# A change to a kernel

A Trainium2 kernel in raw Bass. Each change is traced through the code before it is run; then its result is given, and at the end why.

## The inputs

From the reference program:

~~~python
D_MODEL = 1024
BATCH = 1
SEQ = 1024
DEPTH = 1
RET_HEADS = 8
RET_QK = 64
RET_V = 64
RET_WIDTH = RET_HEADS * RET_V
DIFF_HEADS = 4
DIFF_QK = 64
DIFF_V = 2 * DIFF_QK
DIFF_WIDTH = DIFF_HEADS * DIFF_V
MIX_WIDTH = RET_WIDTH + DIFF_WIDTH
W_RQ = RET_HEADS * RET_QK
W_RK = RET_HEADS * RET_QK
W_RV = RET_WIDTH
W_RG = RET_WIDTH
W_DQ = DIFF_HEADS * 2 * DIFF_QK
W_DK = DIFF_HEADS * 2 * DIFF_QK
W_DV = DIFF_WIDTH
IN_WIDTH = W_RQ + W_RK + W_RV + W_RG + W_DQ + W_DK + W_DV
IN_SPLITS = (W_RQ, W_RQ + W_RK, W_RQ + W_RK + W_RV, W_RQ + W_RK + W_RV + W_RG,
             W_RQ + W_RK + W_RV + W_RG + W_DQ, W_RQ + W_RK + W_RV + W_RG + W_DQ + W_DK)
CHUNK = 128
Q_BLOCK = 128
ROPE_BASE = 10000.0
SUBLN_EPS = 1e-5
LN_EPS = 1e-5
N_EXPERTS = 16
N_GROUPS = 4
EXPERTS_PER_GROUP = N_EXPERTS // N_GROUPS
TOP_K = 2
D_EXPERT = 512
ALPHA = (2 * DEPTH) ** 0.25
BETA = (8 * DEPTH) ** -0.25
N_MOD = 6
kernel_name = 'hybrid_retention_diffattn_moe_deepnorm_adaln'
~~~

The reference program's inputs, by name, type and shape:

~~~text
x: float32 [1, 1024, 1024]
c: float32 [1, 1024]
w_ada: float32 [1, 1024, 6144]
b_ada: float32 [1, 6144]
w_in: float32 [1, 1024, 3584]
w_out: float32 [1, 1024, 1024]
lambda_q1: float32 [1, 64]
lambda_k1: float32 [1, 64]
lambda_q2: float32 [1, 64]
lambda_k2: float32 [1, 64]
diff_subln: float32 [1, 128]
ln_mix_g: float32 [1, 1024]
ln_mix_b: float32 [1, 1024]
ln_ffn_g: float32 [1, 1024]
ln_ffn_b: float32 [1, 1024]
router_w: float32 [1024, 16]
router_b: float32 [16]
w_gate: float32 [1, 16, 1024, 512]
w_up: float32 [1, 16, 1024, 512]
w_down: float32 [1, 16, 512, 1024]
~~~

## The kernel

This version passes the check below. Parts that the changes do not touch are left out, as marked.

~~~python
import math
from contextlib import ExitStack
import concourse.bass as bass
from concourse import mybir
P = 128
D = 1024
S = 1024
NT = S // P
KC = D // P
H = 512
RET_H, DH = 8, 64
PAIRS = RET_H // 2
DIFF_H = 4
NE, NG, EPG = 16, 4, 4
DE = 512
FK = DE // P
MAX_TILES = (2 * S + NE * (P - 1)) // P
IDX_TILES = MAX_TILES + 1
assert IDX_TILES == 1 << 5 and P == 1 << 7
ALPHA = 2.0 ** 0.25
EPS = 1e-5
NEG = -1e30
BIG = 8192.0
LAMBDA_INIT = 0.8 - 0.6 * math.exp(0.0)
CONST_PARTS = [("ident", P), ("causal", P), ("neg_mask", P), ("before", P), ("cos", NT * 32), ("sin", NT * 32),
               ("v_decay", RET_H), ("q_decay", RET_H), ("chunk_decay", PAIRS), ("lower", EPG * EPG), ("steps", NT - 1)]
CONST_AT = {}
# ... lines 28 to 31 left out
CONST_W = _at
RING = 3
RQ, RK, RV, RG, DQ, DK, DV = range(7)
BLOCKS = [("ada", 0), ("ada", 1), ("ada", 2), ("ada", 3), ("in", RQ), ("in", RK), ("ada", 6), ("in", RV), ("ada", 7),
          ("in", RG), ("ada", 8), ("in", DV), ("ada", 9), ("in", DQ), ("ada", 4), ("in", DK), ("ada", 5), ("ada", 10),
          ("ada", 11), ("out", 0), ("out", 1)]
ADA_ORDER = [b for k, b in BLOCKS if k == "ada"]
PROJ_ORDER = [b for k, b in BLOCKS if k == "in"]
def slot_use(kind, b):
    n = BLOCKS.index((kind, b))
    return n % RING, n // RING + 1
def build(nc, x, c, w_ada, b_ada, w_in, w_out, lq1, lk1, lq2, lk2, subln, mix_g, mix_b, ffn_g, ffn_b, router_w,
          router_b, w_gate, w_up, w_down, consts, token_ids, out):
    f32, i32 = mybir.dt.float32, mybir.dt.int32
    ALU, ACT, AX = mybir.AluOpType, mybir.ActivationFunctionType, mybir.AxisListType
    z_rows = nc.dram_tensor("z_rows", (S, D), f32)
    slot_ids = nc.dram_tensor("slot_ids", (IDX_TILES * P, 1), i32)
    y_rows = nc.dram_tensor("y_rows", (MAX_TILES * P, D), f32)
# ... lines 50 to 54 left out
    with ExitStack() as ctx:
        def sb(name, shape, dt=f32):
            return ctx.enter_context(nc.sbuf_tensor(name, shape, dt))
        def sem(name):
            return ctx.enter_context(nc.semaphore(name))
        ring = [sb(f"ring{i}", [P, KC, H]) for i in range(RING)]
        A = sb("region_a", [P, 8192])
        B = sb("region_b", [P, 8192])
        C = sb("region_c", [P, 8192])
        M = sb("region_m", [P, 8192])
        V = sb("region_v", [P, 4096])
# ... lines 66 to 72 left out
        ts_i = sb("ts_i", [1, NE + 1], i32)
        def const(name):
            a, b = CONST_AT[name]
            return cst[:, a:b]
        ident = const("ident")
        cos_t = const("cos").rearrange("p (t a) -> p t a", t=NT)
        sin_t = const("sin").rearrange("p (t a) -> p t a", t=NT)
        hT = A[:].rearrange("p (k s) -> p k s", k=KC)
        probs = A[:, 0:4096].rearrange("p (b c n) -> p b c n", b=2, c=2)
        aT = A[:, 4096:6144].rearrange("p (b n) -> p b n", b=2)
        x1 = A[:].rearrange("p (t d) -> p t d", t=NT)
        xn = B[:].rearrange("p (t d) -> p t d", t=NT)
        rqT = B[:, 0:4096].rearrange("p (c s) -> p c s", c=PAIRS)
        rkT = B[:, 4096:8192].rearrange("p (c s) -> p c s", c=PAIRS)
        dqT, dkT = rqT, rkT
        rk = C[:, 0:4096].rearrange("p (t n) -> p t n", t=NT)
        vs = C[:, 4096:8192].rearrange("p (t n) -> p t n", t=NT)
        g1b = C[:, 0:1024]
        xr = C[:, 1024:3072].rearrange("p (b d) -> p b d", b=2)
        u = C[:, 3072:5120].rearrange("p (b d) -> p b d", b=2)
        z = C[:, 5120:7168].rearrange("p (b d) -> p b d", b=2)
        mixT = C[:, 7168:8192].rearrange("p (k n) -> p k n", k=KC)
        xg = C[:, 0:1024]
        hgT = C[:, 1024:2048].rearrange("p (k n) -> p k n", k=KC)
        sg = C[:, 2048:2560]
        he = C[:, 2560:3072]
        heT = C[:, 3072:3584].rearrange("p (k n) -> p k n", k=FK)
        yb = C[:, 3584:4608]
# ... lines 101 to 118 left out
        def cols(a, n):
            return small[:, a:a + n]
# ... lines 121 to 143 left out
        psum = ctx.enter_context(nc.psum_tensor("psum", [P, 8, H], f32))
        def bank(i):
            return psum[:, i, :]
        def bank2(i):
            return psum[:, i:i + 2, :].rearrange("p b n -> p (b n)")
# ... lines 149 to 163 left out
        hT_dve, proj_done, rot_ready, rotT_done = (
            sem("hT_dve"), sem("proj_done"), sem("rot_ready"), sem("rotT_done"))
        rotT_stored, rs_done, rp_ready, ro_done = (
            sem("rotT_stored"), sem("rs_done"), sem("rp_ready"), sem("ro_done"))
        ro_free, kv_done, state_ready, rvar_ready = (
            sem("ro_free"), sem("kv_done"), sem("state_ready"), sem("rvar_ready"))
# ... lines 170 to 195 left out
        y_out, yg_free, fvar, fstd = (
            sem("y_out"), sem("yg_free"), sem("fvar"), sem("fstd"))
        frstd, fn_ready, ffn_in, dve_step = (
            sem("frstd"), sem("fn_ready"), sem("ffn_in"), sem("dve_step"))
        pool_step = (
            sem("pool_step"))
        av_free = sem("av_free")
        y_zeroed = sem("y_zeroed")
        passed = sem("passed")
        x_in = [sem(f"x_in{i}") for i in range(NT)]
        proj_free = [sem(f"proj_free{i}") for i in range(2)]
        s_done = [sem(f"s_done{i}") for i in range(2)]
        exp_done = [sem(f"exp_done{i}") for i in range(2)]
        xr_in = [sem(f"xr_in{i}") for i in range(2)]
        z_out = [sem(f"z_out{i}") for i in range(2)]
        w_ready = [[sem(f"w_ready{q}{j}") for j in range(3)] for q in range(2)]
        y_in = [[sem(f"y_in{b}{j}") for j in range(2)] for b in range(2)]
        out_done = [sem(f"out_done{i}") for i in range(2)]
        block = ctx.enter_context(nc.Block())
# ... lines 215 to 217 left out
        def bc(ap, shape, at):
            for d in at:
                ap = ap.unsqueeze(d)
            return ap.broadcast_to(shape)
        def wait_nonzero(engine, semaphore, count):
            if count > 0:
                engine.wait_ge(semaphore, count)
        def keys(qb):
            return (qb + 1) * P
        def mod_bank(b):
            return bank(2 if b in (0, 1, 2, 3, 6, 7, 8, 9, 4) else 7)
        def used_up(kind, b):
            if kind == "ada":
                return mod_done, ADA_ORDER.index(b) + 1
            if kind == "in":
                return proj_done, NT * (PROJ_ORDER.index(b) + 1)
            return o_done, NT
        @block.sync
        def _(sp):
            for n, (kind, b) in enumerate(BLOCKS):
                s, _ = slot_use(kind, b)
                if n >= RING:
# ... lines 240 to 242 left out
            def load_expert(e, q):
                gate = w_gate[0][bass.ds(e, 1)].rearrange("o (k p) n -> p (o k) n", p=P)
                up = w_up[0][bass.ds(e, 1)].rearrange("o (k p) n -> p (o k) n", p=P)
                down = w_down[0][bass.ds(e, 1)].rearrange("o (k p) n -> p (o k) n", p=P)
                for j, src in enumerate((gate, up, down)):
                    sp.dma_start(exp_w[q][j], src).then_inc(w_ready[q][j], 16)
            sp.wait_ge(mod_done, len(ADA_ORDER))
            sp.wait_ge(s_done[1], NT * DIFF_H)
            load_expert(0, 0)
            sp.wait_ge(o_done, NT)
# ... lines 253 to 260 left out
        def _(pool):
            pool.dma_start(craw, c.rearrange("o (p k) -> (o p) k", k=KC)).then_inc(small_in, 16)
            pool.dma_start(cst[:], consts).then_inc(consts_in, 16)
            pool.dma_start(b12[:], b_ada[0].rearrange("(b n) -> b n", n=H)).then_inc(small_in, 16)
            for i, v in enumerate((lq1, lk1, lq2, lk2)):
                pool.dma_start(lamv[:, i, :], v[0].partition_broadcast(P)).then_inc(small_in, 16)
            pool.dma_start(subg[:], subln[0].partition_broadcast(P)).then_inc(small_in, 16)
            pool.dma_start(rw[:], router_w.rearrange("(k p) e -> p k e", p=P)).then_inc(small_in, 16)
            pool.dma_start(router_bc[:], router_b.partition_broadcast(P)).then_inc(small_in, 16)
            pool.memset(g2b[:], 0.0).then_inc(pool_step, 1)
            pool.wait_ge(pool_step, 1)
            for g in range(NE, MAX_TILES):
                pool.dma_start(y_rows.ap()[g * P:(g + 1) * P, :], g2b[:]).then_inc(y_zeroed, 16)
            pool.wait_ge(av_done, NT * DIFF_H)
            pool.dma_start(ln_g, mix_g[0].partition_broadcast(P)).then_inc(ln_in, 16)
            pool.dma_start(ln_b, mix_b[0].partition_broadcast(P)).then_inc(ln_in, 16)
            pool.wait_ge(ln_in, 32)
            for t in range(NT):
                pool.wait_ge(un_ready, t + 1)
                pool.tensor_tensor(x1[:, t], u[:, t % 2], ln_g, ALU.mult).then_inc(pool_step, 1)
                pool.wait_ge(pool_step, t + 2)
                pool.tensor_tensor(x1[:, t], x1[:, t], ln_b, ALU.add).then_inc(x1_ready, 1)
            pool.wait_ge(x1_ready, NT)
# ... lines 284 to 311 left out
            def final_affine(t):
                pool.wait_ge(fn_ready, t + 1)
                pool.tensor_tensor(fin[:, t % 2, 0], fin[:, t % 2, 0], ln_g, ALU.mult).then_inc(pool_step, 1)
                pool.wait_ge(pool_step, NT + 2 * t + 2)
                if t >= 2:
                    pool.wait_ge(out_done[t % 2], 16 * (t // 2))
                pool.tensor_tensor(fin[:, t % 2, 1], fin[:, t % 2, 0], ln_b, ALU.add).then_inc(pool_step, 1)
                pool.wait_ge(pool_step, NT + 2 * t + 3)
                pool.dma_start(out_v[:, t], fin[:, t % 2, 1]).then_inc(out_done[t % 2], 16)
# ... lines 321 to 335 left out
        def _(act):
# ... lines 337 to 346 left out
            for t in range(NT):
                act.wait_ge(turned, 2 * t + 1)
                for k in range(4):
                    last = nc.scalar.activation(hT[:, k, t * P:(t + 1) * P], bank((2 * t) % 4)[:, k * P:(k + 1) * P],
                                                ACT.Identity, scale=modcol[:, 1, k:k + 1], bias=modcol[:, 0, k:k + 1])
                last.then_inc(hT_act, 1)
            for i in range(2 * NT):
                t = i % NT
                act.wait_ge(rotT_done, i + 1)
                nc.scalar.activation((rqT, rkT)[i // NT][:, :, t * P:(t + 1) * P],
                                     bank(3 + i % 2).rearrange("p (c n) -> p c n", c=PAIRS), ACT.Copy
                                     ).then_inc(rotT_stored, 1)
            def from_projection(g, dst, func=ACT.Copy, scale=1.0):
                act.wait_ge(proj_done, g + 1)
                nc.scalar.activation(dst, bank(g % 2), func, scale=scale).then_inc(proj_free[g % 2], 1)
            for t in range(NT):
                from_projection(3 * NT + t, ret_out[:, t], ACT.Silu)
            for n in range(NT):
                from_projection(4 * NT + n, dv[:, n])
                act.wait_ge(rvar_ready, n + 1)
                nc.scalar.activation(hstd, hvar, ACT.Sqrt, bias=eps_c, scale=1.0 / DH).then_inc(rstd_ready, 1)
            for b, (dst, scale) in enumerate(((dqT, DH ** -0.5), (dkT, 1.0))):
                for j in range(NT):
                    from_projection((5 + b) * NT + j, dst[:, j // 2, (j % 2) * H:(j % 2 + 1) * H], scale=scale)
            def exps(i):
                for q in range(2):
                    act.wait_ge(max_ready, 2 * i + q + 1)
                    if i >= 2:
                        act.wait_ge(aT_done, i - 1)
                    nc.scalar.activation(probs[:, i % 2, q, 0:keys(i // DIFF_H)], bank2(2 * q)[:, 0:keys(i // DIFF_H)],
                                         ACT.Exp, bias=negmax[:, i % 2, q:q + 1], accum_out=zsum[:, i % 2, q:q + 1]
                                         ).then_inc(exp_done[q], 1)
            exps(0)
            for i in range(NT * DIFF_H):
                if i + 1 < NT * DIFF_H:
                    exps(i + 1)
                act.wait_ge(aT_done, i + 1)
                if i >= 2:
                    act.wait_ge(av_done, i - 1)
                nc.scalar.activation(aT[:, i % 2, 0:keys(i // DIFF_H)], bank2(4)[:, 0:keys(i // DIFF_H)], ACT.Copy
                                     ).then_inc(aT_stored, 1)
            act.wait_ge(ssq_ready, NT)
            nc.scalar.activation(ssq, ssq, ACT.Sqrt, bias=eps_c, scale=1.0 / P).then_inc(rms_std, 1)
            def mixed(t):
                b = t % 2
                if t == 0:
                    for n in range(2):
                        act.dma_start(xr[:, n], x_v[:, n]).then_inc(xr_in[n], 16)
                elif t + 1 < NT:
                    wait_nonzero(act, ovar, t)
                    act.dma_start(xr[:, (t + 1) % 2], x_v[:, t + 1]).then_inc(xr_in[(t + 1) % 2], 16)
                act.wait_ge(mixT_done, t + 1)
                wait_nonzero(act, o_done, t)
                nc.scalar.activation(mixT, bank2(0).rearrange("p (k n) -> p k n", k=KC), ACT.Copy).then_inc(mixT_stored, 1)
                act.wait_ge(ovar, t + 1)
                nc.scalar.activation(l_std[:, b:b + 1], aggr[:, b, 1:2], ACT.Sqrt, bias=eps_c).then_inc(ostd, 1)
                act.wait_ge(orstd, t + 1)
                nc.scalar.activation(u[:, b], u[:, b], ACT.Identity, scale=l_rstd[:, b:b + 1], bias=l_nb[:, b:b + 1]
                                     ).then_inc(un_ready, 1)
            def routed(t):
                b = t % 2
                act.wait_ge(zvar, t + 1)
                nc.scalar.activation(z_std[:, b:b + 1], z_aggr[:, b, 1:2], ACT.Sqrt, bias=eps_c).then_inc(zstd, 1)
                act.wait_ge(zrstd, t + 1)
                if t >= 2:
                    act.wait_ge(z_out[b], 16 * (t // 2))
                    act.wait_ge(zT_done, t - 1)
                nc.scalar.activation(z[:, b], x1[:, t], ACT.Identity, scale=z_rstd[:, b:b + 1], bias=z_nb[:, b:b + 1]
                                     ).then_inc(z_ready, 1)
                act.wait_ge(z_ready, t + 1)
                act.dma_start(z_rows.ap()[t * P:(t + 1) * P, :], z[:, b]).then_inc(z_out[b], 16)
                act.wait_ge(zT_done, t + 1)
                wait_nonzero(act, logits_done, t)
                for k in range(4):
                    last = nc.scalar.activation(h2T[:, k], bank(4)[:, k * P:(k + 1) * P], ACT.Identity,
                                                scale=modcol[:, 3, k:k + 1], bias=modcol[:, 2, k:k + 1])
                last.then_inc(h2_act, 1)
            for t in range(NT + 1):
                if t < NT:
                    mixed(t)
                if t >= 1:
                    routed(t - 1)
            act.wait_ge(lmax_ready, 1)
            nc.scalar.activation(r_exp, r_exp, ACT.Exp).then_inc(lexp_done, 1)
            act.wait_ge(starts_ready, 1)
            total = act.value_load(ts_i[0:1, NE:NE + 1], min_val=NE, max_val=MAX_TILES)
            def modulate_gathered():
                for k in range(KC):
                    last = nc.scalar.activation(hgT[:, k], bank2(2)[:, k * P:(k + 1) * P], ACT.Identity,
                                                scale=modcol[:, 3, k:k + 1], bias=modcol[:, 2, k:k + 1])
                last.then_inc(hg_stored, 1)
            act.sem_inc(silu_done, 1)
# ... lines 439 to 449 left out
            for t in range(NT):
# ... lines 451 to 454 left out
                if t >= 2:
                    act.wait_ge(pool_step, NT + 2 * (t - 2) + 3)
                nc.scalar.activation(fin[:, b, 0], x1[:, t], ACT.Identity, scale=l_rstd[:, b:b + 1],
                                     bias=l_nb[:, b:b + 1]).then_inc(fn_ready, 1)
        @block.vector
        def _(dve):
            steps = [0]
            def link(ins):
                steps[0] += 1
                ins.then_inc(dve_step, 1)
                dve.wait_ge(dve_step, steps[0])
            def mark(ins):
                steps[0] += 1
                ins.then_inc(dve_step, 1)
            def wait_marks():
                dve.wait_ge(dve_step, steps[0])
            def statistics(src, st, ag, ready):
                mark(nc.vector.bn_stats(st[:, 0:6], src[:, 0:H]))
                mark(nc.vector.bn_stats(st[:, 6:12], src[:, H:D]))
                wait_marks()
                nc.vector.bn_aggr(ag, st.rearrange("p (s n) -> p s n", s=2)).then_inc(ready, 1)
            def invert(sd, ag, rs, nb, ready):
                link(nc.vector.reciprocal(rs, sd))
                nc.vector.tensor_scalar(nb, ag[:, 0:1], rs, -1.0, ALU.mult, ALU.mult).then_inc(ready, 1)
# ... lines 479 to 494 left out
            def ada_sum(b):
                s, uses = slot_use("ada", b)
                w = ring[s]
                dve.wait_ge(slot_loaded[s], 16 * uses)
                link(nc.vector.tensor_scalar(w[:, 0, :], w[:, 0, :], cond[:, 0:1], None, ALU.mult))
                for k in range(1, KC):
                    ins = nc.vector.scalar_tensor_tensor(out=w[:, 0, :], in0=w[:, k, :], scalar=cond[:, k:k + 1],
                                                         in1=w[:, 0, :], op0=ALU.mult, op1=ALU.add)
                    if k < KC - 1:
                        link(ins)
                ins.then_inc(ada_summed, 1)
            def mod_store(b):
                dve.wait_ge(mod_done, ADA_ORDER.index(b) + 1)
                vec, half = b // 2, b % 2
                if vec in (2, 5):
                    dst = (g1b if vec == 2 else g2b[:, :])[:, half * H:(half + 1) * H]
                    nc.vector.tensor_copy(dst, mod_bank(b)).then_inc(mod_stored, 1)
                else:
                    at, one = {0: (0, 0.0), 1: (1, 1.0), 3: (2, 0.0), 4: (3, 1.0)}[vec]
                    nc.vector.tensor_scalar(modcol[:, at, half * 4:half * 4 + 4], mod_bank(b)[:, 0:4], one, None,
                                            ALU.add).then_inc(mod_stored, 1)
# ... lines 516 to 535 left out
            for i in range(2 * NT):
                t = i % NT
                dve.wait_ge(proj_done, i + 1)
                v = bank(i % 2).rearrange("p (h a d) -> p h a d", h=RET_H, a=2)
                ta = t1.rearrange("p (h a d) -> p h a d", h=RET_H, a=2)
# ... lines 541 to 545 left out
                mark(nc.vector.tensor_tensor(tb[:, :, 0], v[:, :, 1], sin_b, ALU.mult))
                nc.vector.tensor_tensor(tb[:, :, 1], v[:, :, 0], sin_b, ALU.mult).then_inc(proj_free[i % 2], 1)
                wait_marks()
                dve.wait_ge(proj_free[i % 2], i // 2 + 1)
                if 2 <= i < NT:
                    dve.wait_ge(rotT_done, i - 1)
                dst = (qrot[:, t % 2] if i < NT else rk[:, t]).rearrange("p (h a d) -> p h a d", h=RET_H, a=2)
                mark(nc.vector.tensor_tensor(dst[:, :, 0], ta[:, :, 0], tb[:, :, 0], ALU.subtract))
                nc.vector.tensor_tensor(dst[:, :, 1], ta[:, :, 1], tb[:, :, 1], ALU.add).then_inc(rot_ready, 1)
            ada_sum(6)
            for t in range(NT):
                g = 2 * NT + t
                dve.wait_ge(proj_done, g + 1)
                nc.vector.tensor_tensor(vs[:, t].rearrange("p (h d) -> p h d", h=RET_H),
                                        bank(g % 2).rearrange("p (h d) -> p h d", h=RET_H),
                                        bc(const("v_decay"), [P, RET_H, DH], (2,)), ALU.mult
                                        ).then_inc(proj_free[g % 2], 1)
                if t == 4:
                    mod_store(6)
# ... lines 565 to 569 left out
            for n in range(NT):
                dve.wait_ge(rs_done, n + 1)
                wait_nonzero(dve, ro_done, n)
                mark(nc.vector.tensor_tensor(pm[:, 0], bank(3).rearrange("p (c n) -> p c n", c=PAIRS),
                                             bc(const("causal"), [P, PAIRS, P], (1,)), ALU.mult))
                nc.vector.tensor_tensor(pm[:, 1], bank(4).rearrange("p (c n) -> p c n", c=PAIRS),
                                        bc(const("causal"), [P, PAIRS, P], (1,)), ALU.mult).then_inc(rp_ready, 1)
                if n == 4:
                    mod_store(8)
                dve.wait_ge(ro_done, n + 1)
                o = t1.rearrange("p (c r d) -> p c r d", c=PAIRS, r=2)
                oh = t1.rearrange("p (h d) -> p h d", h=RET_H)
# ... lines 582 to 607 left out
                link(nc.vector.reciprocal(hstd, hstd))
                link(nc.vector.tensor_tensor(xc, xc, bc(hstd, [P, RET_H, DH], (2,)), ALU.mult))
                if n == 0:
                    dve.wait_ge(proj_free[0], 4 * NT // 2)
                    dve.wait_ge(proj_free[1], 4 * NT // 2)
                mark(nc.vector.tensor_tensor(ret_out[:, n], t2, ret_out[:, n], ALU.mult))
            for b in (9, 4, 5, 10):
# ... lines 615 to 618 left out
            def maxima(i):
                for q in range(2):
                    dve.wait_ge(s_done[q], i + 1)
                    nc.vector.tensor_reduce(negmax[:, i % 2, q:q + 1], bank2(2 * q)[:, 0:keys(i // DIFF_H)], AX.X, ALU.max,
                                            negate=True).then_inc(max_ready, 1)
            def combine(i):
                b, qb, h = i % 2, i // DIFF_H, i % DIFF_H
                dve.wait_ge(exp_done[0], i + 1)
                dve.wait_ge(exp_done[1], i + 1)
                link(nc.vector.reciprocal(zinv[:, b], zsum[:, b]))
                mark(nc.vector.tensor_copy(r1[:, qb % 2, h:h + 1], zinv[:, b, 0:1]))
                link(nc.vector.scalar_tensor_tensor(out=zinv[:, b, 1:2], in0=zinv[:, b, 1:2], scalar=zsum[:, b, 0:1],
                                                    in1=nlam, op0=ALU.mult, op1=ALU.mult))
                nc.vector.scalar_tensor_tensor(out=probs[:, b, 0, 0:keys(qb)], in0=probs[:, b, 1, 0:keys(qb)],
                                               scalar=zinv[:, b, 1:2], in1=probs[:, b, 0, 0:keys(qb)],
                                               op0=ALU.mult, op1=ALU.add).then_inc(a_ready, 1)
            def heads_out(qb):
                dve.wait_ge(av_done, DIFF_H * (qb + 1))
                o = dif_out[:, qb].rearrange("p (h e) -> p h e", h=DIFF_H)
                nc.vector.tensor_tensor(o, bank(6).rearrange("p (h e) -> p h e", h=DIFF_H),
                                        bc(r1[:, qb % 2], [P, DIFF_H, P], (2,)), ALU.mult).then_inc(av_free, 1)
                dve.wait_ge(av_free, qb + 1)
                link(nc.vector.tensor_tensor(sqt.rearrange("p (h e) -> p h e", h=DIFF_H), o, o, ALU.mult))
                nc.vector.tensor_reduce(ssq[:, qb * DIFF_H:(qb + 1) * DIFF_H], sqt.rearrange("p (h e) -> p h e", h=DIFF_H),
                                        AX.X, ALU.add).then_inc(ssq_ready, 1)
            maxima(0)
            for i in range(NT * DIFF_H):
                if i + 1 < NT * DIFF_H:
                    maxima(i + 1)
                combine(i)
                if i % DIFF_H == 0 and i > 0:
                    heads_out(i // DIFF_H - 1)
                if i == 5:
                    ada_sum(11)
                if i == 7:
                    mod_store(11)
            heads_out(NT - 1)
            dve.wait_ge(rms_std, 1)
            link(nc.vector.reciprocal(ssq, ssq))
            def mix(t):
                o = dif_out[:, t].rearrange("p (h e) -> p h e", h=DIFF_H)
                link(nc.vector.tensor_tensor(o, o, bc(ssq[:, t * DIFF_H:(t + 1) * DIFF_H], [P, DIFF_H, P], (2,)), ALU.mult))
                nc.vector.tensor_tensor(o, o, bc(subg[:], [P, DIFF_H, P], (1,)), ALU.mult).then_inc(mix_ready, 1)
            def mixed(t):
                b = t % 2
                if t + 1 < NT:
                    mix(t + 1)
                dve.wait_ge(o_done, t + 1)
                nc.vector.tensor_tensor(u[:, b], bank2(2), g1b, ALU.mult).then_inc(o_free, 1)
                dve.wait_ge(o_free, t + 1)
                dve.wait_ge(xr_in[b], 16 * (t // 2 + 1))
                link(nc.vector.scalar_tensor_tensor(out=u[:, b], in0=xr[:, b], scalar=ALPHA, in1=u[:, b],
                                                    op0=ALU.mult, op1=ALU.add))
                statistics(u[:, b], stat[:, b], aggr[:, b], ovar)
                dve.wait_ge(ostd, t + 1)
                invert(l_std[:, b:b + 1], aggr[:, b], l_rstd[:, b:b + 1], l_nb[:, b:b + 1], orstd)
            def routed(t):
                b = t % 2
                dve.wait_ge(x1_ready, t + 1)
                statistics(x1[:, t], z_stat[:, b], z_aggr[:, b], zvar)
                dve.wait_ge(zstd, t + 1)
                invert(z_std[:, b:b + 1], z_aggr[:, b], z_rstd[:, b:b + 1], z_nb[:, b:b + 1], zrstd)
                dve.wait_ge(zT_done, t + 1)
                wait_nonzero(dve, logits_done, t)
                for k in range(4, KC):
                    last = nc.vector.tensor_scalar(h2T[:, k], bank(5)[:, (k - 4) * P:(k - 3) * P],
                                                   modcol[:, 3, k:k + 1], modcol[:, 2, k:k + 1], ALU.mult, ALU.add)
                last.then_inc(h2_dve, 1)
            mix(0)
            for t in range(NT + 1):
                if t < NT:
                    mixed(t)
                if t >= 1:
                    routed(t - 1)
            dve.wait_ge(logits_done, NT)
            dve.wait_ge(z_out[0], 16 * NT // 2)
            dve.wait_ge(z_out[1], 16 * NT // 2)
            te = lambda a: a.rearrange("p (t e) -> p t e", e=NE)
            link(nc.vector.tensor_tensor(te(r_exp), te(bank(7)[:, 0:NT * NE]), bc(router_bc[:], [P, NT, NE], (1,)), ALU.add))
            link(nc.vector.tensor_reduce(r_row, te(r_exp), AX.X, ALU.max))
            nc.vector.tensor_tensor(te(r_exp), te(r_exp), bc(r_row, [P, NT, NE], (2,)), ALU.subtract).then_inc(lmax_ready, 1)
            dve.wait_ge(lexp_done, 1)
            link(nc.vector.tensor_reduce(r_row, te(r_exp), AX.X, ALU.add))
            link(nc.vector.reciprocal(r_row, r_row))
            link(nc.vector.tensor_tensor(te(r_prob), te(r_exp), bc(r_row, [P, NT, NE], (2,)), ALU.mult))
            lower = const("lower").rearrange("p (e j) -> p e j", e=EPG)
            def ranks(values, n, gt, ge, rank):
                v = values.rearrange("p (g e) -> p g e", e=EPG)
                g4 = gt.rearrange("p (g e j) -> p g e j", e=EPG, j=EPG)
                q4 = ge.rearrange("p (g e j) -> p g e j", e=EPG, j=EPG)
                vj, ve = bc(v, [P, n, EPG, EPG], (2,)), bc(v, [P, n, EPG, EPG], (3,))
                mark(nc.vector.tensor_tensor(g4, vj, ve, ALU.is_gt))
                link(nc.vector.tensor_tensor(q4, vj, ve, ALU.is_equal))
                link(nc.vector.tensor_tensor(q4, q4, bc(lower, [P, n, EPG, EPG], (1,)), ALU.mult))
                link(nc.vector.tensor_tensor(g4, g4, q4, ALU.add))
                link(nc.vector.tensor_reduce(rank, g4, AX.X, ALU.add))
# ... lines 715 to 774 left out
            def last_norm(t):
                b = t % 2
                dve.wait_ge(fstd, t + 1)
                invert(l_std[:, b:b + 1], aggr[:, b], l_rstd[:, b:b + 1], l_nb[:, b:b + 1], frstd)
# ... lines 779 to 793 left out
        def _(pe):
            mm, tr = nc.tensor.matmul, nc.tensor.transpose
            def modulation(b):
                m = ADA_ORDER.index(b)
                vec = b // 2
                pe.wait_ge(ada_summed, m + 1)
                if m >= 1:
                    pe.wait_ge(mod_stored, m)
                w, out_b = ring[slot_use("ada", b)[0]], mod_bank(b)
                if vec in (2, 5):
                    mm(out_b, ones[:], w[:, 0, :], start=True, stop=False)
                    last = mm(out_b, ident[0:12, b:b + 1].broadcast_to([12, P]), b12[:, :], start=False, stop=True)
                else:
                    for q in range(4):
                        mm(out_b[:, q:q + 1], w[:, 0, q * P:(q + 1) * P], ones[:, 0:1], start=True, stop=False)
                        last = mm(out_b[:, q:q + 1], b12[:, q * P:(q + 1) * P], ident[0:12, b:b + 1],
                                  start=False, stop=True)
                last.then_inc(mod_done, 1)
# ... lines 812 to 828 left out
            def project(b, j):
# ... lines 830 to 833 left out
                if g >= 2:
                    pe.wait_ge(proj_free[g % 2], g // 2)
                for k in range(KC):
                    if b in (DQ, DK):
                        last = mm(bank(g % 2), ring[s][:, k, (j // 2) * P:(j // 2 + 1) * P],
                                  hT[:, k, (j % 2) * H:(j % 2 + 1) * H], start=(k == 0), stop=(k == KC - 1))
                    else:
                        last = mm(bank(g % 2), hT[:, k, j * P:(j + 1) * P], ring[s][:, k, :],
                                  start=(k == 0), stop=(k == KC - 1))
                last.then_inc(proj_done, 1)
            def turn_rotated(i):
                pe.wait_ge(rot_ready, i + 1)
                if i >= 2:
                    pe.wait_ge(rotT_stored, i - 1)
                src = qrot[:, i % 2] if i < NT else rk[:, i - NT]
                for p in range(PAIRS):
                    last = tr(bank(3 + i % 2)[:, p * P:(p + 1) * P], src[:, p * P:(p + 1) * P], ident)
                last.then_inc(rotT_done, 1)
# ... lines 852 to 866 left out
            for n in range(NT):
                wait_nonzero(pe, rp_ready, n)
                here = slice(n * P, (n + 1) * P)
                for p in range(PAIRS):
                    for r in range(2):
                        rows = slice(r * DH, (r + 1) * DH)
                        last = mm(bank(3 + r)[:, p * P:(p + 1) * P], rkT[rows, p, here], rqT[rows, p, here],
                                  start=True, stop=True)
                last.then_inc(rs_done, 1)
                project(DV, n)
                if n == 3:
                    modulation(8)
                pe.wait_ge(rp_ready, n + 1)
                wait_nonzero(pe, ro_free, n)
                if n >= 1:
                    wait_nonzero(pe, state_ready, n)
                for p in range(PAIRS):
                    for r in range(2):
                        h = 2 * p + r
                        rows = slice(r * DH, (r + 1) * DH)
                        o = bank(5 + r)[:, p * DH:(p + 1) * DH]
                        last = mm(o, pm[:, r, p], vs[:, n, h * DH:(h + 1) * DH], start=True, stop=(n == 0))
                        if n > 0:
                            last = mm(o, rqT[rows, p, here], state[rows, p], start=False, stop=True)
                last.then_inc(ro_done, 1)
                if n < NT - 1:
                    for p in range(PAIRS):
                        last = mm(bank(7)[:, p * P:(p + 1) * P], rk[:, n, p * P:(p + 1) * P], vs[:, n, p * P:(p + 1) * P],
                                  start=True, stop=True)
                    last.then_inc(kv_done, 1)
            for j in range(NT):
                project(DQ, j)
                if j == 3:
                    modulation(9)
            for j in range(NT):
                project(DK, j)
                if j == 3:
                    modulation(4)
            modulation(5)
            modulation(10)
            pe.wait_ge(proj_free[0], 7 * NT // 2)
            pe.wait_ge(proj_free[1], 7 * NT // 2)
            def scores(i):
                qb, h = i // DIFF_H, i % DIFF_H
                for q in range(2):
                    rows = slice(q * DH, (q + 1) * DH)
                    if i >= 1:
                        wait_nonzero(pe, exp_done[q], i)
                    for a in range(0, keys(qb), H):
                        n = min(H, keys(qb) - a)
                        diagonal = a + n == keys(qb)
                        mm(bank(2 * q + a // H)[:, 0:n], dqT[rows, h, qb * P:(qb + 1) * P], dkT[rows, h, a:a + n],
                           start=True, stop=not diagonal)
                    mm(bank(2 * q + a // H)[:, n - P:n], ident, const("neg_mask"), start=False, stop=True
                       ).then_inc(s_done[q], 1)
            scores(0)
            for i in range(NT * DIFF_H):
                qb, h = i // DIFF_H, i % DIFF_H
                if i + 1 < NT * DIFF_H:
                    scores(i + 1)
                if i == 6:
                    modulation(11)
                pe.wait_ge(a_ready, i + 1)
                wait_nonzero(pe, aT_stored, i)
                for kb in range(qb + 1):
                    last = tr(bank2(4)[:, kb * P:(kb + 1) * P], probs[:, i % 2, 0, kb * P:(kb + 1) * P], ident)
                last.then_inc(aT_done, 1)
                pe.wait_ge(aT_stored, i + 1)
                if h == 0:
                    wait_nonzero(pe, av_free, qb)
                for kb in range(qb + 1):
                    last = mm(bank(6)[:, h * P:(h + 1) * P], aT[:, i % 2, kb * P:(kb + 1) * P],
                              dv[:, kb, h * P:(h + 1) * P], start=(kb == 0), stop=(kb == qb))
                last.then_inc(av_done, 1)
            def mixed(t):
                pe.wait_ge(mix_ready, t + 1)
                wait_nonzero(pe, mixT_stored, t)
                for k in range(KC):
                    src = ret_out if k < 4 else dif_out
                    last = tr(bank(k // 4)[:, (k % 4) * P:(k % 4 + 1) * P], src[:, t, (k % 4) * P:(k % 4 + 1) * P], ident)
                last.then_inc(mixT_done, 1)
                pe.wait_ge(mixT_stored, t + 1)
                wait_nonzero(pe, o_free, t)
                for half in range(2):
                    s, uses = slot_use("out", half)
                    if t == 0:
                        pe.wait_ge(slot_loaded[s], 16 * uses)
                    for k in range(KC):
                        last = mm(bank(2 + half), mixT[:, k], ring[s][:, k, :], start=(k == 0), stop=(k == KC - 1))
                last.then_inc(o_done, 1)
            def routed(t):
                pe.wait_ge(z_ready, t + 1)
                wait_nonzero(pe, h2_act, t)
                wait_nonzero(pe, h2_dve, t)
                for k in range(KC):
                    last = tr(bank(4 + k // 4)[:, (k % 4) * P:(k % 4 + 1) * P], z[:, t % 2, k * P:(k + 1) * P], ident)
                last.then_inc(zT_done, 1)
                pe.wait_ge(h2_act, t + 1)
                pe.wait_ge(h2_dve, t + 1)
                for k in range(KC):
                    last = mm(bank(7)[:, t * NE:(t + 1) * NE], h2T[:, k], rw[:, k], start=(k == 0), stop=(k == KC - 1))
                last.then_inc(logits_done, 1)
            pe.wait_ge(exp_done[0], NT * DIFF_H)
            pe.wait_ge(exp_done[1], NT * DIFF_H)
            pe.wait_ge(mod_stored, len(ADA_ORDER))
            for t in range(NT + 1):
                if t < NT:
                    mixed(t)
                if t >= 1:
                    routed(t - 1)
            pe.wait_ge(mask_ready, 1)
            mm(bank(0)[:, 0:NT * NE], const("before"), r_mask, start=True, stop=True)
            mm(bank(1)[:, 0:NT * NE], ones[:], r_mask, start=True, stop=True).then_inc(count_done, 1)
            def turn_gathered(done):
                pe.wait_ge(gathered, done * 16 + 16)
                pe.wait_ge(hg_stored, done)
                for k in range(KC):
                    last = tr(bank2(2)[:, k * P:(k + 1) * P], xg[:, k * P:(k + 1) * P], ident)
                last.then_inc(xgT_done, 1)
            pe.wait_ge(slots_ready, 1)
# ... lines 987 to 991 left out
            with pe.Fori(0, NE // 2) as i:
                for q in range(2):
# ... lines 994 to 999 left out
                    with pe.Fori(first, end) as g:
                        pe.wait_ge(hg_stored, g + 1)
                        pe.wait_ge(silu_done, g + 1)
                        for k in range(KC):
                            last = mm(bank(0), hgT[:, k], w_g[:, k, :], start=(k == 0), stop=(k == KC - 1))
                        last.then_inc(gate_done, 1)
                        pe.wait_ge(he_ready, g + 1)
                        for k in range(KC):
                            last = mm(bank(1), hgT[:, k], w_u[:, k, :], start=(k == 0), stop=(k == KC - 1))
                        last.then_inc(up_done, 1)
                        turn_gathered(g + 1)
                        pe.wait_ge(he_ready, g + 2)
                        pe.wait_ge(heT_stored, g + 1)
                        for k in range(FK):
                            last = tr(bank(4)[:, k * P:(k + 1) * P], he[:, k * P:(k + 1) * P], ident)
                        last.then_inc(heT_done, 1)
                        pe.wait_ge(heT_stored, g + 2)
# ... lines 1017 to 1022 left out
def table_of_constants():
# ... lines 1024 to 1030 left out
    parts = {
# ... lines 1032 to 1040 left out
        "lower": np.tile((np.arange(EPG)[None, :] < np.arange(EPG)[:, None]).reshape(1, -1), (P, 1)),
        "steps": np.tile(P * np.arange(1, NT)[None, :], (P, 1)),
    }
    return np.ascontiguousarray(np.concatenate([np.asarray(parts[n], np.float32) for n, _ in CONST_PARTS], axis=1))
_INS = ["x", "c", "w_ada", "b_ada", "w_in", "w_out", "lambda_q1", "lambda_k1", "lambda_q2", "lambda_k2", "diff_subln",
        "ln_mix_g", "ln_mix_b", "ln_ffn_g", "ln_ffn_b", "router_w", "router_b", "w_gate", "w_up", "w_down"]
def kernel(**inputs):
# ... lines 1048 to 1054 left out
    for name in _INS + ["consts", "token_ids"]:
        a = np.ascontiguousarray(inputs[name] if name in inputs else tables[name])
        arrays[f"in_{name}"] = a
        args.append(nc.dram_tensor(f"in_{name}", a.shape, mybir.dt.from_np(a.dtype), kind="ExternalInput").ap())
    out = nc.dram_tensor("out", (1, S, D), mybir.dt.float32, kind="ExternalOutput").ap()
# ... lines 1060 to 1063 left out
~~~

## The check

Each version is built for the chip and then run in the instruction-level simulator with its race detector on. The run must end, and the outputs must be finite and agree with the reference within bounds. A version can fail by a data race, a semaphore race, a deadlock, NaN or inf, wrong values, a read of memory that it has not written, or a refusal by the build. The simulator fills memory that was never written with NaN and refuses most reads of bytes that still belong to an earlier tile.

## Change 1, to the kernel above

~~~diff
--- before.py
+++ after.py
@@ -84,10 +84,11 @@
         xn = B[:].rearrange("p (t d) -> p t d", t=NT)
         rqT = B[:, 0:4096].rearrange("p (c s) -> p c s", c=PAIRS)
         rkT = B[:, 4096:8192].rearrange("p (c s) -> p c s", c=PAIRS)
-        dqT, dkT = rqT, rkT
+        dkT = rkT
         rk = C[:, 0:4096].rearrange("p (t n) -> p t n", t=NT)
         vs = C[:, 4096:8192].rearrange("p (t n) -> p t n", t=NT)
         g1b = C[:, 0:1024]
+        dqT = [rqT, C[:, 1024:5120].rearrange("p (c s) -> p c s", c=DIFF_H)]
         xr = C[:, 1024:3072].rearrange("p (b d) -> p b d", b=2)
         u = C[:, 3072:5120].rearrange("p (b d) -> p b d", b=2)
         z = C[:, 5120:7168].rearrange("p (b d) -> p b d", b=2)
@@ -202,6 +203,7 @@
         av_free = sem("av_free")
         y_zeroed = sem("y_zeroed")
         passed = sem("passed")
+        dq_zeroed = sem("dq_zeroed")
         x_in = [sem(f"x_in{i}") for i in range(NT)]
         proj_free = [sem(f"proj_free{i}") for i in range(2)]
         s_done = [sem(f"s_done{i}") for i in range(2)]
@@ -271,6 +273,10 @@
             pool.wait_ge(pool_step, 1)
             for g in range(NE, MAX_TILES):
                 pool.dma_start(y_rows.ap()[g * P:(g + 1) * P, :], g2b[:]).then_inc(y_zeroed, 16)
+            pool.wait_ge(rs_done, NT)
+            pool.wait_ge(ro_done, NT)
+            pool.memset(dqT[0][DH:P], 0.0).then_inc(dq_zeroed, 1)
+            pool.memset(dqT[1][0:DH], 0.0).then_inc(dq_zeroed, 1)
             pool.wait_ge(av_done, NT * DIFF_H)
             pool.dma_start(ln_g, mix_g[0].partition_broadcast(P)).then_inc(ln_in, 16)
             pool.dma_start(ln_b, mix_b[0].partition_broadcast(P)).then_inc(ln_in, 16)
@@ -365,9 +371,16 @@
                 from_projection(4 * NT + n, dv[:, n])
                 act.wait_ge(rvar_ready, n + 1)
                 nc.scalar.activation(hstd, hvar, ACT.Sqrt, bias=eps_c, scale=1.0 / DH).then_inc(rstd_ready, 1)
-            for b, (dst, scale) in enumerate(((dqT, DH ** -0.5), (dkT, 1.0))):
-                for j in range(NT):
-                    from_projection((5 + b) * NT + j, dst[:, j // 2, (j % 2) * H:(j % 2 + 1) * H], scale=scale)
+            for j in range(NT):
+                g = 5 * NT + j
+                act.wait_ge(proj_done, g + 1)
+                for q in range(2):
+                    rows = slice(q * DH, (q + 1) * DH)
+                    last = nc.scalar.activation(dqT[q][rows, j // 2, (j % 2) * H:(j % 2 + 1) * H], bank(g % 2)[rows, :],
+                                                ACT.Copy, scale=DH ** -0.5)
+                last.then_inc(proj_free[g % 2], 1)
+            for j in range(NT):
+                from_projection(6 * NT + j, dkT[:, j // 2, (j % 2) * H:(j % 2 + 1) * H])
             def exps(i):
                 for q in range(2):
                     act.wait_ge(max_ready, 2 * i + q + 1)
@@ -376,15 +389,18 @@
                     nc.scalar.activation(probs[:, i % 2, q, 0:keys(i // DIFF_H)], bank2(2 * q)[:, 0:keys(i // DIFF_H)],
                                          ACT.Exp, bias=negmax[:, i % 2, q:q + 1], accum_out=zsum[:, i % 2, q:q + 1]
                                          ).then_inc(exp_done[q], 1)
-            exps(0)
-            for i in range(NT * DIFF_H):
-                if i + 1 < NT * DIFF_H:
-                    exps(i + 1)
+            def store_turned(i):
                 act.wait_ge(aT_done, i + 1)
                 if i >= 2:
                     act.wait_ge(av_done, i - 1)
                 nc.scalar.activation(aT[:, i % 2, 0:keys(i // DIFF_H)], bank2(4)[:, 0:keys(i // DIFF_H)], ACT.Copy
                                      ).then_inc(aT_stored, 1)
+            for i in range(NT * DIFF_H):
+                if i >= 2:
+                    store_turned(i - 2)
+                exps(i)
+            store_turned(NT * DIFF_H - 2)
+            store_turned(NT * DIFF_H - 1)
             act.wait_ge(ssq_ready, NT)
             nc.scalar.activation(ssq, ssq, ACT.Sqrt, bias=eps_c, scale=1.0 / P).then_inc(rms_std, 1)
             def mixed(t):
@@ -643,11 +659,11 @@
                                         AX.X, ALU.add).then_inc(ssq_ready, 1)
             maxima(0)
             for i in range(NT * DIFF_H):
+                if i % DIFF_H == 1 and i > 1:
+                    heads_out(i // DIFF_H - 1)
+                combine(i)
                 if i + 1 < NT * DIFF_H:
                     maxima(i + 1)
-                combine(i)
-                if i % DIFF_H == 0 and i > 0:
-                    heads_out(i // DIFF_H - 1)
                 if i == 5:
                     ada_sum(11)
                 if i == 7:
@@ -906,31 +922,26 @@
             modulation(10)
             pe.wait_ge(proj_free[0], 7 * NT // 2)
             pe.wait_ge(proj_free[1], 7 * NT // 2)
-            def scores(i):
+            pe.wait_ge(dq_zeroed, 2)
+            def scores(i, q):
                 qb, h = i // DIFF_H, i % DIFF_H
-                for q in range(2):
-                    rows = slice(q * DH, (q + 1) * DH)
-                    if i >= 1:
-                        wait_nonzero(pe, exp_done[q], i)
-                    for a in range(0, keys(qb), H):
-                        n = min(H, keys(qb) - a)
-                        diagonal = a + n == keys(qb)
-                        mm(bank(2 * q + a // H)[:, 0:n], dqT[rows, h, qb * P:(qb + 1) * P], dkT[rows, h, a:a + n],
-                           start=True, stop=not diagonal)
-                    mm(bank(2 * q + a // H)[:, n - P:n], ident, const("neg_mask"), start=False, stop=True
-                       ).then_inc(s_done[q], 1)
-            scores(0)
-            for i in range(NT * DIFF_H):
-                qb, h = i // DIFF_H, i % DIFF_H
-                if i + 1 < NT * DIFF_H:
-                    scores(i + 1)
-                if i == 6:
-                    modulation(11)
+                wait_nonzero(pe, exp_done[q], i)
+                for a in range(0, keys(qb), H):
+                    n = min(H, keys(qb) - a)
+                    diagonal = a + n == keys(qb)
+                    mm(bank(2 * q + a // H)[:, 0:n], dqT[q][:, h, qb * P:(qb + 1) * P], dkT[:, h, a:a + n],
+                       start=True, stop=not diagonal)
+                mm(bank(2 * q + a // H)[:, n - P:n], ident, const("neg_mask"), start=False, stop=True
+                   ).then_inc(s_done[q], 1)
+            def turn_probs(i):
+                qb = i // DIFF_H
                 pe.wait_ge(a_ready, i + 1)
                 wait_nonzero(pe, aT_stored, i)
                 for kb in range(qb + 1):
                     last = tr(bank2(4)[:, kb * P:(kb + 1) * P], probs[:, i % 2, 0, kb * P:(kb + 1) * P], ident)
                 last.then_inc(aT_done, 1)
+            def times_v(i):
+                qb, h = i // DIFF_H, i % DIFF_H
                 pe.wait_ge(aT_stored, i + 1)
                 if h == 0:
                     wait_nonzero(pe, av_free, qb)
@@ -938,6 +949,17 @@
                     last = mm(bank(6)[:, h * P:(h + 1) * P], aT[:, i % 2, kb * P:(kb + 1) * P],
                               dv[:, kb, h * P:(h + 1) * P], start=(kb == 0), stop=(kb == qb))
                 last.then_inc(av_done, 1)
+            for i in range(NT * DIFF_H + 2):
+                if i >= 2:
+                    turn_probs(i - 2)
+                if i < NT * DIFF_H:
+                    scores(i, 0)
+                if i >= 2:
+                    times_v(i - 2)
+                if i < NT * DIFF_H:
+                    scores(i, 1)
+                if i == 7:
+                    modulation(11)
             def mixed(t):
                 pe.wait_ge(mix_ready, t + 1)
                 wait_nonzero(pe, mixT_stored, t)
@@ -969,11 +991,11 @@
             pe.wait_ge(exp_done[0], NT * DIFF_H)
             pe.wait_ge(exp_done[1], NT * DIFF_H)
             pe.wait_ge(mod_stored, len(ADA_ORDER))
-            for t in range(NT + 1):
+            for t in range(NT + 2):
                 if t < NT:
                     mixed(t)
-                if t >= 1:
-                    routed(t - 1)
+                if t >= 2:
+                    routed(t - 2)
             pe.wait_ge(mask_ready, 1)
             mm(bank(0)[:, 0:NT * NE], const("before"), r_mask, start=True, stop=True)
             mm(bank(1)[:, 0:NT * NE], ones[:], r_mask, start=True, stop=True).then_inc(count_done, 1)
~~~

### Trace

1. The diff, hunk by hunk.
- `dqT` becomes a list: `rqT` (B, 0:4096) and C 1024:5120. `dkT` stays `rkT`.
- New semaphore `dq_zeroed`.
- Pool: waits on `rs_done` and `ro_done`, then two memsets, on partitions 64..127 of `dqT[0]` and 0..63 of `dqT[1]`.
- ACT: each DQ projection is copied as two 64-partition halves; DK goes to `dkT`.
- ACT attention loop: `store_turned(i-2)`, then `exps(i)`; two stores at the end.
- DVE: `combine(i)` before `maxima(i+1)`; `heads_out` at i % 4 == 1.
- PE: `scores(i, q)` contracts over 128 partitions; a two-trip software pipeline; `modulation(11)` at i == 7.
- PE tail: `range(NT + 2)` with `routed(t - 2)`. The `mixed`/`routed` loops of ACT and DVE are not in the diff.

2. Are the old bytes dead when the memsets and copies land? B 0:4096 was `rqT`, last read by PE in the `rs_done` and `ro_done` matmuls. C 1024:5120 covers parts of `rk` and `vs`. `vs[:, 7]` is last read by the eighth `ro_done` group; the last `kv_done` group (n=6) precedes it. Pool waits for both counts at 8. The Trainium skill's TensorE page states that MATMULs start and complete in program order, so `ro_done` = 8 also covers the kv matmuls. ACT's first DQ copy waits `proj_done` >= 41, which PE raises later than those reads. Closed by `pool.wait_ge(ro_done, NT)` and that wait.

3. Who writes every byte of `dqT` before `scores(0, 0)`? ACT writes `dqT[0]` rows 0..63 and `dqT[1]` rows 64..127, with j giving h = j // 2 and columns (j % 2) * 512, so all 4 x 1024 columns are filled. Pool fills the other halves with 0. PE waits `proj_free` at 28 for each parity and `dq_zeroed` at 2. Each `proj_free` increment sits on the second half copy; ACT is FIFO, so the first half is covered. Multiplying the other half of `dkT` by zero leaves the 64-row product, as `dkT` is fully written. The memset operands are SBUF, legal for Pool.

4. Does C 1024:5120 get overwritten too early? `xr` loads start in ACT `mixed(0)`, after `act.wait_ge(ssq_ready, NT)`. That follows `heads_out(7)`, which needs `av_done` 32, and `times_v(31)` comes after every score. `g1b` occupies 0:1024 and does not touch it. Closed.

5. Attention pipeline, first trips. PE i=0: `scores(0,0)`, `scores(0,1)`. DVE `maxima(0)` gives `max_ready` 2; ACT `exps(0)`; DVE `combine(0)`, then `maxima(1)`. PE i=1 needs `exp_done[q]` >= 1, met by `exps(0)`. PE i=2: `turn_probs(0)` needs `a_ready` 1, met; `scores(2,0)` needs `exp_done[0]` 2, from `exps(1)`, which needs `max_ready` 4 from `maxima(1)`. ACT i=2: `store_turned(0)` needs `aT_done` 1, then `times_v(0)` gets `aT_stored` 1. `exps(2)` needs `max_ready` 6, from `maxima(2)` after `combine(1)`. No cycle.

6. Middle trip with `heads_out(0)`, DVE i=5: it needs `av_done` 4, from `times_v(3)` at PE i=5. Before it, PE needs `a_ready` 4 and `exp_done[0]` 5; `exps(4)` needs `max_ready` 10, from `maxima(4)` at DVE i=3. ACT's `store_turned(3)` precedes `exps(5)`. `times_v(4)` at PE i=6 needs `av_free` 1, from that `heads_out(0)`; before it `scores(6,0)` needs `exps(5)`, whose `maxima(5)` ran at DVE i=4. Runs through.

7. Buffers in that loop. `exps(i)` rewrites `probs` and `zsum` slot i % 2 after `aT_done` >= i-1, which implies `combine(i-2)`. `maxima(i+1)` rewrites the `negmax` slot of `exps(i-1)`, already awaited in `combine(i-1)`. `turn_probs(i)` waits `aT_stored` i for banks 4 and 5. Score banks 0..3 are guarded by `exp_done[q]`. Banks are not shared between concurrently active engines without a wait.

8. `modulation(11)`: DVE `ada_sum(11)` at i=5 needs `maxima(6)` only. PE issues at i=7 after `scores(7,1)`; DVE `mod_store(11)` at i=7 follows `maxima(8)`, fed by PE i=8, after the modulation. Bank 7 is free. Last trips, PE i=32 and 33: `turn_probs(30)`, `times_v(30)`, then 31; ACT's two trailing `store_turned` calls match.

9. Tail: do the three engines agree on order? PE now issues mixed(0), mixed(1), mixed(2), routed(0), mixed(3), routed(1)... ACT issues mixed(0), mixed(1), routed(0), mixed(2)... DVE has the same order as ACT.
PE `mixed(0)` and `mixed(1)`: `mixT_stored` 1 and 2 come from ACT's `mixed(0)`, `mixed(1)`. `mix_ready` 2 comes from DVE `mix(1)` in `mixed(0)`, and 3 from `mix(2)` in `mixed(1)`. So PE enters `mixed(2)`, turns the eight blocks, raises `mixT_done` to 3, then executes `pe.wait_ge(mixT_stored, t + 1)`, needing 3.

10. Who raises `mixT_stored` to 3? Only ACT `mixed(2)`. ACT is then in `routed(0)`: `zvar` and `zrstd` come from DVE, `z_ready` becomes 1, the DMA is issued, and `act.wait_ge(zT_done, t + 1)` needs `zT_done` 1. `zT_done` is raised only in PE `routed(0)`, which PE's program places after `mixed(2)`. So PE waits for ACT `mixed(2)`, ACT waits for PE `routed(0)`, and neither can move. DVE also stops in its `routed(0)` at `dve.wait_ge(zT_done, t + 1)`.

11. Could anything else break this cycle? Pool's loop only multiplies `x1` and raises `x1_ready`; it does not touch either semaphore. The left-out lines of the ACT and DVE bodies are not inside these loops. The cycle does not depend on timing: semaphore values are fixed by program order on each engine.

12. Weighing: the attention rewrite holds on the traced trips, including the new C region, closed by `ro_done` and `dq_zeroed`. The tail holds a certain cycle at t=2 on every schedule, with PE at `mixT_stored` 3 and ACT at `zT_done` 1. No earlier race was found. The forecast is a hang in the mixing/routing phase, after attention completes.

Verdict before the run: it deadlocks (chance of passing: 2 in 100).

### Result

The version deadlocked.

~~~text
DeadlockException: Deadlock detected!
simulate(): machine quiescent with 28 timeline(s) still parked — deadlock:
  core 0 I-206: parked on SemWait { wait: SyncWait { sync_type: semaphore, id: 146, ant_name: Some("un_ready"), wait_mode: sem_ge_imm, wait_value: Some(3), wait_reg: None }, receive_overhead_ns: 35 }
  core 0 I-2448: parked on SemWait { wait: SyncWait { sync_type: semaphore, id: 152, ant_name: Some("zT_done"), wait_mode: sem_ge_imm, wait_value: Some(1), wait_reg: None }, receive_overhead_ns: 7 }
[cut]
~~~

## Trying a fix

Step 10 found it: `zT_done` >= 1 is the `routed(0)` wait of ACT or DVE, while PE stands in `mixed(2)`; `un_ready` >= 3 is Pool at t=2, starved by ACT. The message is cut. ACT and DVE need PE's order, plus a guard on `u`.

~~~diff
--- before.py
+++ after.py
@@ -438,9 +438,9 @@
                                                 scale=modcol[:, 3, k:k + 1], bias=modcol[:, 2, k:k + 1])
                 last.then_inc(h2_act, 1)
-            for t in range(NT + 1):
+            for t in range(NT + 2):
                 if t < NT:
                     mixed(t)
-                if t >= 1:
-                    routed(t - 1)
+                if t >= 2:
+                    routed(t - 2)
             act.wait_ge(lmax_ready, 1)
             nc.scalar.activation(r_exp, r_exp, ACT.Exp).then_inc(lexp_done, 1)
@@ -681,4 +681,5 @@
                     mix(t + 1)
                 dve.wait_ge(o_done, t + 1)
+                wait_nonzero(dve, x1_ready, t - 1)
                 nc.vector.tensor_tensor(u[:, b], bank2(2), g1b, ALU.mult).then_inc(o_free, 1)
                 dve.wait_ge(o_free, t + 1)
@@ -702,9 +703,9 @@
                 last.then_inc(h2_dve, 1)
             mix(0)
-            for t in range(NT + 1):
+            for t in range(NT + 2):
                 if t < NT:
                     mixed(t)
-                if t >= 1:
-                    routed(t - 1)
+                if t >= 2:
+                    routed(t - 2)
             dve.wait_ge(logits_done, NT)
             dve.wait_ge(z_out[0], 16 * NT // 2)
~~~

All three engines now run `mixed(2)` before `routed(0)`, so the cycle is gone. The later `routed` no longer protects `u[:, t % 2]` from DVE while Pool reads tile t-2; `x1_ready` >= t-1 restores that order and needs only ACT's `mixed(t-2)`. Other slots keep their own waits. Left-out aliases, or a second fault hidden after the hang, remain the risk; a pass is likely. Chance of passing: 88 in 100.

The patched version passed the check.

The pass confirms that one trip order on all three engines ends the hang, with the attention rewrite kept; the patched version was not run on a chip. The patch cures the fault; `z_ready` for `routed(t - 2)` now comes after ACT `mixed(t)`. No run tested the `x1_ready` guard alone. "needs only ACT's `mixed(t-2)`" is false: Pool also waits for `ln_in`.

## Why change 1 failed

The deciding rule, from the code, is that an increment which stands behind an engine's blocked wait is not raised until that wait is met, so two engines that each hold the other's increment behind their own wait never move. Before the change PE, ACT and DVE all ran `routed(0)` before `mixed(2)`. A chip would hang too, since no engine can supply the missing increments (not run).

The trace in hindsight. The forecast of a hang was right, and by the real cause: step 9 found the unequal lags and step 10 closed the cycle.

Step 8 is false in "needs `maxima(6)` only": `ada_sum(11)` also waits on `slot_loaded[s]`, and at i=5 `heads_out(0)` and `combine(5)` stand before it.

Step 11 is false in "only multiplies `x1`": Pool multiplies `u` by `ln_g` into `x1`, then adds `ln_b`, incrementing `pool_step` on the way. The cycle is unaffected, but that read of `u` is why the deeper lag on DVE needs a guard.

The patched version keeps the attention rewrite and the zeroed query halves, so its pass settles, for the check and not for the chip, the try's doubt about a second fault behind the hang.

To carry over. When a change moves waits or increments within one engine's order, as a deeper pipeline lag does, write out the per-trip order of every engine that exchanges semaphores with it, and check that no chain of waits closes on itself. An awaited increment may stand behind a partner's own wait, as long as that wait can be met before the first engine moves on.
